# A change to a kernel

A Trainium2 kernel in raw Bass. Each change is traced through the code before it is run; then its result is given, and at the end why.

## The inputs

From the reference program:

~~~python
D_MODEL = 1024
BATCH = 1
SEQ = 256
DEPTH = 2
N_MIXERS = 2
D_FF = 2816
HG_HEADS = 8
HG_KEY = D_MODEL // HG_HEADS
HG_VAL = D_MODEL // HG_HEADS
HG_CHUNK = 64
FOX_HEADS = 16
FOX_HEAD_DIM = D_MODEL // FOX_HEADS
Q_BLOCK = 128
N_HG_LAYERS = (DEPTH + 1) // 2
N_FOX_LAYERS = DEPTH // 2
EPS = 1e-6
MASK_VALUE = -1e30
MIN_GATE = 1e-30
N_A_LAYERS = DEPTH // 2
N_B_LAYERS = DEPTH - N_A_LAYERS
CONV_WIDTH = 3
N_HEADS = 16
N_KV_GROUPS = 4
HEADS_PER_GROUP = N_HEADS // N_KV_GROUPS
HEAD_DIM = D_MODEL // N_HEADS
N_BRANCH = 3
CMP_BLOCK = 32
CMP_STRIDE = 16
CMP_HIDDEN = 2 * HEAD_DIM
SLC_BLOCK = 64
N_SELECT = 16
WINDOW = 512
N_BUCKETS = 32
MAX_EXACT = N_BUCKETS // 2
MAX_DISTANCE = 4096
NEG = -1e30
BIG = 1e30
_drawn_inputs = setup_inputs
def setup_inputs(seed=0):
    out = dict(first_inputs(seed))
    for name, value in second_inputs(seed + 1).items():
        if name != "x":
            out[name + "_2"] = value
    return out
def setup_inputs(seed=0):
    import zlib
    import numpy as np
    out = dict(_drawn_inputs(seed))
    spreads = {}
    factors = {'fox_q_norm_g': 5.418,
     'fox_k_norm_g': 6.003,
     'ffn1_norm_2': 5.656,
     'ffn2_norm_2': 8.0,
     'attn_q_norm_2': 8.0,
     'kv_norm_2': 8.0,
     'k_norm_2': 8.0,
     'cmp_pe_k_2': 8.0,
     'cmp_pe_v_2': 27.456,
     'rel_bias_2': 4.354}
    for name, (base, spread) in spreads.items():
        noise = np.random.default_rng([zlib.crc32(name.encode()), seed]).standard_normal(out[name].shape)
        drawn = base * np.exp(spread * noise) if base else spread * noise
        out[name] = __import__('jax').numpy.asarray(drawn.astype(out[name].dtype))
    for name, factor in factors.items():
        out[name] = (out[name] * factor).astype(out[name].dtype)
    return out
~~~

## The kernel

This version passes the check below. Parts that the changes do not touch are left out, as marked.

~~~python
from contextlib import ExitStack
import numpy as np
import concourse.bass as bass
import concourse.mybir as mybir
from concourse.alu_op_type import AluOpType as ALU
ACT = mybir.ActivationFunctionType
AX = mybir.AxisListType
F32 = mybir.dt.float32
F32R = mybir.dt.float32r
I32 = mybir.dt.int32
P = 128
D = 1024
# ... lines 13 to 42 left out
STAGES = ["ffn", "hgrn", "ffn", "ffn", "fox", "ffn", "ffn", "conv", "ffn", "kv", "ffn", "nsa", "ffn"]
# ... lines 44 to 49 left out
U = [0, 1, 3, 4, 5, 7, 8, 9, 11, 12, 13, 14, 16]
U_HGRN_O, U_FOX_O, U_CONV_Z, U_NSA_O = 2, 6, 10, 15
X = [0, 1, 2, 3, 4, 5, 6, 7, 8, None, 9, 10, 11]
DIAG = {S_HGRN: 0, S_FOX: 1, S_CONV: 2, S_KV: 3, S_NSA: 4}
GAIN = {S_HGRN: G_NORM + 8, S_FOX: G_NORM + 32, S_CONV: G_MIX, S_KV: G_KV, S_NSA: G_MIX + 8}
# ... lines 55 to 61 stand in the diff
    while c < NCH:
        paired = c in PAIRED.get(f, ())
        out.append(("S" if paired else "N", c))
        c += 2 if paired else 1
    return out
B11, B21, T2, T1, T3, B22, T4 = range(7)
A_S1, A_S2, A_S3, A_S4 = range(4)
def _count_operands():
    first, before, used, products = [], [], [], 0
    starts = {N0[S_FFN[f]] + c for f, c in PAIRS}
    for n in range(N_ALL + 1):
        first.append(len(used))
        before.append(products)
# ... lines 75 to 80 left out
    return first, before, used
OPN, PDN, USED = _count_operands()
T3_BY_POOL = [p for p, (f, c) in enumerate(PAIRS) if c != PAIRED[f][0] or f in (2, 4)]
# ... lines 84 to 103 left out
w_hi w_lo prod wo_hi wo_lo second acc narrow_mm
turned scaled xt_hi xt_lo squares ms root rstd diag x_new
# ... lines 106 to 117 left out
b11_in b12_in b21_in b22_in t3_in st_add st_t3 sa_raw ss_hi ss_lo st_cp st_c masks_in
own_act own_dve own_pool
""".split()
class Queue:
    def __init__(self, eng, own=None):
        self.e, self.own, self.n, self.met = eng, own, 0, {}
    def wait_ge(self, sem, value):
        if value > self.met.get(sem.name, 0):
            self.e.wait_ge(sem, value)
            self.met[sem.name] = value
# ... lines 128 to 131 left out
class Memory:
# ... lines 133 to 181 left out
    def area(self, at, *shape, parts=P):
        n = int(np.prod(shape))
# ... lines 184 to 189 left out
    def piece(self, tile, n, half, k=None):
        w, at = self.source[n][1], (OPN[n] + half) % 4
        if k is None:
# ... lines 193 to 196 left out
    def pair_views(self):
        self.up0, self.sa1, self.p1s = self.area(0, CW), self.area(CW, CW), self.area(14336, CW)
# ... lines 199 to 202 left out
        self.silu0 = self.silu_[:].rearrange("p a b -> p (a b)")
# ... lines 204 to 207 left out
    def scaled_x(self, s, t):
        return self.xg0 if t == 0 and S_FFN.index(s) in PAIRED else self.xg
    def h_of(self, f, c, t):
        for a in PAIRED.get(f, ()):
# ... lines 212 to 222 left out
        at = 13312
# ... lines 224 to 323 left out
def sp_program(g, sp):
    plain = [n for n in range(N_ALL) if n not in PAIR_CHUNKS]
    def chunk(i):
        if i == len(plain):
            return
        src, w = g.source[plain[i]]
        for half in range(2):
            if i:
                sp.wait_ge(g.w_lo, 4 * (OPN[plain[i - 1]] + half) + 4)
            for to, view in src(half):
                sp.e.dma_start(to(g.raw[:, half, :, 0:w]), view).then_inc((g.landed0, g.landed1)[half], 16)
    def out(m, dst, src):
        sp.wait_ge(g.wo_lo, 2 * m)
        sp.e.dma_start(dst, src).then_inc(g.landed_out, 16)
    weights = ffn_weights(g.t)
    def block(p, i):
        f, c = PAIRS[p]
        v = weights[f][0].rearrange("(k p) (g n) -> p k g n", p=P, g=2)
        if p:
            op = OPN[N0[S_FFN[PAIRS[p - 1][0]]] + PAIRS[p - 1][1]]
            sp.wait_ge(g.w_lo, 4 * (op + (T1, T3, T4, B22)[i]) + 4)
            sp.wait_ge(g.st_add, 3 * p)
        sp.e.dma_start(g.blocks[i], v[:, i // 2 * 4:i // 2 * 4 + 4, i % 2, c * FC:(c + 2) * FC]).then_inc(
            (g.b11_in, g.b12_in, g.b21_in, g.b22_in)[i], 16)
# ... lines 348 to 352 left out
    chunk(0)
    f, i, p = 0, 0, 0
    for s, kind in enumerate(STAGES):
        if kind == "ffn":
            w_out = weights[f][1].rearrange("(c k p) n -> c p k n", p=P, k=FC // P)
            def w_out_chunk(c):
                if f == 7 and c == 0:
# ... lines 360 to 393 stand in the diff
                    if next_pair_early(p):
                        for which in (0, 1, 3, 2):
                            block(p + 1, which)
# ... lines 397 to 402 stand in the diff
            f += 1
            continue
        if kind in ("fox", "nsa"):
            w, c0, wd, m = ((g.t["fox_w_in"][0], 4 * D, FOX_HEADS, M_FOX) if kind == "fox" else
                            (g.t["attn_w_q_2"][0], D, 3 * NSA_HEADS, M_NSA))
            out(m, g.narrow(g.raw_out, wd), w[:, c0:c0 + wd].rearrange("(k p) n -> p k n", p=P))
        for c in range(CHUNKS[kind]):
            i += 1
            chunk(i)
    o = g.t["out"].rearrange("o (t p) d -> p (o t) d", p=P)
    for t in range(NT):
        for half in range(2):
            cols = slice(half * CW, (half + 1) * CW)
            sp.wait_ge(g.x_new, 4 * X[-1] + 2 * t + half + 1)
            sp.e.dma_start(o[:, t, cols], g.x[:, t, cols]).then_inc(g.stored, 16)
    sp.wait_ge(g.stored, 64)
def conv_z(split):
    return split[:].rearrange("p a b -> p (a b)").rearrange("p (k n) -> p k n", k=KT)
def pe_product(g, pe, n, t, out, u, w=CW, feature_major=False, slot=None, both=False):
# ... lines 422 to 446 left out
    last.then_inc(g.prod, 1)
def act_split(g, act, n, half, k=None):
# ... lines 449 to 451 left out
    if OPN[n] + half >= 4:
        act.wait_ge(g.prod, USED[OPN[n] + half - 4])
    w = g.source[n][1]
    raw = g.raw[:, half, :, 0:w] if k is None else g.raw[:, half, k, 0:w]
    act.e.activation(g.piece(g.wh, n, half, k), raw, ACT.Copy).then_inc(g.w_hi, 4 if k is None else 1)
def dve_split(g, dve, n, half, k=None):
    if n == N_ALL:
        return
    dve.wait_ge(g.w_hi, 4 * (OPN[n] + half) + (4 if k is None else k + 1))
    w = g.source[n][1]
    raw = g.raw[:, half, :, 0:w] if k is None else g.raw[:, half, k, 0:w]
    dve.e.tensor_tensor(g.piece(g.wl, n, half, k), raw, g.piece(g.wh, n, half, k).bitcast(F32),
                        ALU.subtract).then_inc(g.w_lo, 4 if k is None else 1)
def elementwise_chunk(g, q, split, n, read, slot=None, by_tile=False, between=None):
    for t in range(2):
# ... lines 467 to 475 left out
        read(t)
def x_tile(g, t, k):
    return g.x[:, t, k * P:(k + 1) * P]
def pe_wait_x(g, pe, s, t, half):
    before = s - 2 if s > 0 and STAGES[s - 1] == "kv" else s - 1
    if s == 0:
        pe.wait_ge((g.x_in0, g.x_in1)[t], 16)
    elif STAGES[before] == "ffn":
        pe.wait_ge(g.x_new, 4 * X[before] + 2 * t + half + 1)
    else:
        pe.wait_ge(g.x_new, 4 * X[before] + 2 * half + t + 1)
def act_wait_x(g, act, s, t, half):
    before = s - 2 if s > 0 and STAGES[s - 1] == "kv" else s - 1
    if s == 0:
        act.wait_ge((g.x_in0, g.x_in1)[t], 16)
    elif STAGES[before] == "ffn":
        act.wait_ge(g.x_new, 4 * X[before] + 2 * t + half + 1)
    else:
        act.wait_ge(g.x_new, 4 * X[before] + 2 * half + t + 1)
# ... lines 495 to 518 left out
def act_high(g, act, s, t, half):
    act.wait_ge(g.scaled, 4 * S_FFN.index(s) + 2 * t + half + 1)
    act.wait_ge(g.prod, PDN[N0[s]] - (1 if s == S_FFN[6] and t == 0 else 0))
    act.e.activation(g.xt_hi_[:, 4 * half:4 * half + 4, t * P:(t + 1) * P],
                     g.scaled_x(s, t)[:, half, :].rearrange("p (k n) -> p k n", k=4), ACT.Copy).then_inc(g.xt_hi, 4)
def dve_scaled(g, dve, s, t, half, gain):
# ... lines 525 to 527 left out
    dve.wait_ge(g.ss_lo, 4 * len([f for f in PAIRED if S_FFN[f] < s]))
# ... lines 529 to 549 left out
def act_mixer_turn_x(g, act, s):
# ... lines 551 to 554 left out
    act.wait_ge(g.prod, PDN[N0[s]])
# ... lines 556 to 571 left out
def dve_ms(g, dve, s, t):
    dve.wait_ge(g.squares, 4 * R[s] + 2 * t + 2)
    dve.e.tensor_scalar(g.sums[:, t, 2:3], g.sums[:, t, 0:1], 1.0 / D, EPS, ALU.mult, ALU.add).then_inc(g.ms, 1)
# ... lines 575 to 604 left out
def act_turn_o(g, act, u, n, t, half):
    act.wait_ge(g.turned, 4 * turned_before(u) + 2 * t + half + 1)
    act.wait_ge(g.prod, PDN[n] + t + 1)
# ... lines 608 to 614 left out
def early_tile(j, turn):
    if j in (KT + 4, KT + 6):
        turn((j - KT - 4) // 2)
def pe_out(g, pe, s, u, n, both=False, free=None, late_tile=None):
    for c in range(2):
        for t in range(NT):
            if c:
                pe.wait_ge(g.x_new, 4 * X[s] + t + 1)
# ... lines 623 to 629 left out
def dve_out(g, dve, s, n):
    for c in range(2):
        def read(t):
            cols = slice(c * CW, (c + 1) * CW)
            dve.wait_ge(g.prod, PDN[n + c] + t + 1)
            dve.e.tensor_tensor(g.x[:, t, cols], g.bank[t][:], g.x[:, t, cols], ALU.add).then_inc(g.x_new, 1)
        elementwise_chunk(g, dve, dve_split, n + c, read)
def pe_pair(g, pe, f, p, turn, second, q, pending):
    s, c = S_FFN[f], PAIRS[p][1]
    n, u, j = N0[S_FFN[f]] + c, U[S_FFN[f]], list(PAIRED).index(f)
    x = lambda half, t: tuple(v[:, 4 * half:4 * half + 4, t * P:(t + 1) * P] for v in (g.xt_hi_, g.xt_lo_))
    a, y, z = g.bank[0], g.bank[1], g.tr[1]
    def product(bank, of_x, i):
        op = OPN[n] + i
        pe.wait_ge(g.w_lo, 4 * op + 4)
        hi, lo = of_x
        wh, wl, mm = g.wh[:, op % 4], g.wl[:, op % 4], pe.e.matmul
        for k in range(KT // 2):
            mm(bank[:], hi[:, k], wh[:, k], start=k == 0, stop=False)
            mm(bank[:], hi[:, k], wl[:, k], start=False, stop=False)
# ... lines 650 to 656 stand in the diff
    product(z, x(0, 0), B11)
# ... lines 658 to 667 stand in the diff
    product(a, summed(A_S4), B22)
    pe.wait_ge(g.st_c, 7 * p + 3)
    product(z, x(1, 1), T4)
    second(q)
def pe_ffn(g, pe, f, slot=None, chunks=1):
# ... lines 673 to 676 left out
    def turn(c):
        if c == 0 and f == 0:
            pe.wait_ge(g.other_gains, 1)
        if c in PAIRED.get(f, ()):
            pe.wait_ge(g.h, 22 * f + 2 * c + 4)
        for t in range(NT):
            pe.wait_ge(g.h, 22 * f + 2 * c + t + 1)
        pe.wait_ge(g.ht_lo, 12 * f + c)
        for i in range(FC // P):
            for t in range(NT):
                at = i * NT + t
                ins = pe.e.transpose(g.tr[0][:, at * P:(at + 1) * P], g.h_of(f, c, t)[:, i * P:(i + 1) * P], g.ident[:])
        ins.then_inc(g.h_turned, 1)
    def second(c):
        if c == 0 and f == 5:
            pe.wait_ge(g.kv_rows, 1)
        elif c == 0 and f == 6:
            pe.wait_ge(g.kv_gelu, 2)
            pe.wait_ge(g.kv_vc, 1)
            pe.wait_ge(g.kv_kc, 1)
            pe.wait_ge(g.kv_vcb, 2)
        pe.wait_ge(g.ht_lo, 12 * f + c + 1)
        pe.wait_ge(g.wo_lo, 2 * m_of(f, c) + 2)
        for t in range(NT):
            for half in range(2):
                a, cols = 2 * t + half, slice(half * CW, (half + 1) * CW)
                for i in range(FC // P):
                    at = i * NT + t
                    mm, o = pe.e.matmul, g.accs[a][:]
                    mm(o, g.hth[:, at, :], g.oh[:, i, cols], start=(c == 0 and i == 0), stop=False)
                    mm(o, g.hth[:, at, :], g.ol[:, i, cols], start=False, stop=False)
                    ins = mm(o, g.htl[:, at, :], g.oh[:, i, cols], start=False, stop=False)
        ins.then_inc(g.second, 2)
    before, pending, all_units = None, None, units(f)
    for at, (form, c) in enumerate(all_units):
        after = all_units[at + 1][0] if at + 1 < len(all_units) else None
        if form == "S":
            pe_pair(g, pe, f, PAIRS.index((f, c)), turn, second, c - 1, pending)
            before, pending = form, None
            continue
        slot_c = (lambda j, c=c: slot(2 * KT * c + j)) if slot and c < chunks else None
        if before == "S" and after is None:
            turn(c - 2)
        for t in range(NT):
            if slot_c:
                slot_c(t * KT)
            if before == "S":
                pe.wait_ge(g.st_c, 7 * PAIRS.index((f, c - 2)) + 6 - t)
# ... lines 725 to 727 left out
            if t == 0 and c:
                if before == "S" and after is None:
                    second(c - 2)
                    turn(c - 1)
                elif before == "S":
                    turn(c - 2)
                else:
                    if pending is not None:
                        second(pending)
                    turn(c - 1)
        if before == "S" and after is None:
            pending = None
        elif before == "S":
            second(c - 2)
            turn(c - 1)
            pending = c - 1
        elif after == "S":
            pending = c - 1
        elif 0 < c < NCH - 1:
            second(c - 1)
            pending = None
        before = form
    for c in (NCH - 2, NCH - 1):
        for i in range(FC // P):
# ... lines 752 to 766 left out
            if c == NCH - 1:
                continue
            ins.then_inc(g.second, 1)
# ... lines 770 to 779 left out
def act_block(g, act, p, i):
    f, c = PAIRS[p]
    op = OPN[N0[S_FFN[f]] + c] + i
    if i in (B11, B21, B22):
        act.wait_ge({B11: g.b11_in, B21: g.b21_in, B22: g.b22_in}[i], 16 * (p + 1))
    elif i == T3:
        wait_t3(g, act, p)
    else:
        act.wait_ge(g.st_add, 3 * p + {T2: 1, T4: 2, T1: 3}[i])
    act.wait_ge(g.prod, USED[op - 4])
    act.e.activation(g.wh[:, op % 4], g.block_of(i), ACT.Copy).then_inc(g.w_hi, 4)
def dve_block(g, dve, p, i):
    f, c = PAIRS[p]
    op = OPN[N0[S_FFN[f]] + c] + i
    dve.wait_ge(g.w_hi, 4 * op + 4)
    dve.e.tensor_tensor(g.wl[:, op % 4], g.block_of(i), g.wh[:, op % 4].bitcast(F32), ALU.subtract).then_inc(g.w_lo, 4)
def dve_block_sum(g, dve, p, i):
# ... lines 797 to 799 left out
    if i == T3:
# ... lines 801 to 804 left out
        dve.e.tensor_tensor(b12, b12, b22, ALU.add).then_inc(g.st_t3, 1)
    elif i == T2:
        wait_t3(g, dve, p)
        dve.wait_ge(g.w_lo, 4 * (op + B11) + 4)
        dve.e.tensor_tensor(b11, b11, b12, ALU.add).then_inc(g.st_add, 1)
    elif i == T4:
        dve.wait_ge(g.w_lo, 4 * (op + B21) + 4)
        dve.wait_ge(g.st_add, 3 * p + 1)
        dve.e.tensor_tensor(b21, b21, b11, ALU.add).then_inc(g.st_add, 1)
    else:
        dve.wait_ge(g.b22_in, 16 * (p + 1))
        dve.wait_ge(g.w_lo, 4 * (op + T2) + 4)
        dve.wait_ge(g.st_add, 3 * p + 2)
        dve.e.tensor_tensor(b11, b11, b22, ALU.subtract).then_inc(g.st_add, 1)
def pool_pairs(g, pool, f):
    w = ffn_weights(g.t)[f][0].rearrange("(k p) (g n) -> p k g n", p=P, g=2)
    for p, (owner, c) in enumerate(PAIRS):
        if owner == f and p in T3_BY_POOL:
            pool.wait_ge(g.b12_in, 16 * (p + 1))
# ... lines 824 to 835 stand in the diff
    s, j = S_FFN[f], list(PAIRED).index(f)
    a11, a12, a21, a22 = g.xg0[:, 0, :], g.xg0[:, 1, :], g.xg[:, 0, :], g.xg[:, 1, :]
    dve.wait_ge(g.scaled, 4 * f + 4)
    dve.wait_ge(g.xt_lo, 16 * U[s] + 16)
    if i == A_S1:
        dve.wait_ge(g.ss_lo, 4 * j)
        dve.e.tensor_tensor(g.sa1, a22, a21, ALU.subtract).then_inc(g.sa_raw, 1)
    elif i == A_S2:
        dve.wait_ge(g.sa_raw, 4 * j + 1)
        dve.e.scalar_tensor_tensor(a22, g.sa1, -1.0, a11, ALU.mult, ALU.subtract).then_inc(g.sa_raw, 1)
    elif i == A_S3:
        dve.wait_ge(g.sa_raw, 4 * j + 2)
        dve.e.tensor_tensor(a21, a11, a21, ALU.subtract).then_inc(g.sa_raw, 1)
    else:
        dve.wait_ge(g.sa_raw, 4 * j + 3)
        dve.e.scalar_tensor_tensor(a12, a12, -1.0, a22, ALU.mult, ALU.subtract).then_inc(g.sa_raw, 1)
def act_ffn(g, act, f, slot=None, first=None, loads=None, chunks=1):
# ... lines 853 to 861 left out
    def used_out(c):
        if c:
            act.wait_ge(g.second, 20 * f + 2 * c)
# ... lines 865 to 867 left out
    def turn(c):
        act.wait_ge(g.h_turned, 12 * f + c + 1)
        used_out(c)
        act.e.activation(g.hth[:], g.tr[0][:].rearrange("p (i n) -> p i n", n=P), ACT.Copy).then_inc(g.ht_hi, 1)
    def weights_out(c):
        act.wait_ge(g.landed_out, 16 * (m_of(f, c) + 1))
        used_out(c)
        act.e.activation(g.oh[:], g.raw_out[:], ACT.Copy).then_inc(g.wo_hi, 2)
# ... lines 876 to 883 stand in the diff
            act.wait_ge(g.silu, 22 * PAIRS[p - 1][0] + 2 * PAIRS[p - 1][1] + 4)
        act.e.activation(g.p1s, g.tr[1][:], ACT.Copy).then_inc(g.st_cp, 1)
        act_block(g, act, p, T3)
        act.wait_ge(g.st_c, 7 * p + 1)
        act.wait_ge(g.rstd, 2 * R[s] + 1)
        act.e.activation(g.silu0, g.silu0, ACT.Silu, scale=g.rstd_[:, 0:1]).then_inc(g.silu, 2)
        act_block(g, act, p, B22)
        act_block(g, act, p, T4)
        act_split(g, act, n + 2, 0)
        turn(q)
        weights_out(q)
        act_split(g, act, n + 2, 1)
        act.wait_ge(g.st_c, 7 * p + 7)
# ... lines 897 to 899 left out
        act.e.activation(g.sq[:], g.p1s, ACT.Silu, scale=g.rstd_[:, 1:2]).then_inc(g.silu, 2)
    before, pending, all_units = None, None, units(f)
    for at, (form, c) in enumerate(all_units):
        after = all_units[at + 1][0] if at + 1 < len(all_units) else None
        def read(t):
            act.wait_ge(g.prod, PDN[n0 + c] + t + 1)
            act.wait_ge(g.rstd, 2 * R[s] + t + 1)
            act.wait_ge(g.h, 22 * f + 2 * (c - 1) + t + 1 + (before == "S" and t == 0))
            act.e.activation(g.silu_[:, t, :], g.bank[t][:, 0:FC], ACT.Silu,
                             scale=g.rstd_[:, t:t + 1]).then_inc(g.silu, 1)
        def beside(j):
            slot(2 * KT * c + j)
            if c and j == 1:
                weights_out(c - 1)
        slot_c = beside if slot and c < chunks else None
        if form == "S":
            pair(PAIRS.index((f, c)), c - 1, pending)
            pending = None
# ... lines 918 to 935 stand in the diff
            if after is None and before == "S":
                turn(c - 2)
                weights_out(c - 2)
            elif before == "S":
                weights_out(c - 2)
            else:
                turn(pending)
                weights_out(pending)
            act_split(g, act, n0 + c + 1, 0)
            read(0)
            if after is not None and before == "S":
                turn(c - 2)
                pending = c - 1
            else:
                turn(c - 1)
                weights_out(c - 1)
                pending = None
            act_split(g, act, n0 + c + 1, 1)
            read(1)
        else:
            if c and not slot_c:
                weights_out(c - 1)
            elementwise_chunk(g, act, act_split, n0 + c, read, slot_c, by_tile=bool(slot_c),
                              between=(lambda: turn(c - 1)) if c else None)
        before = form
    c = NCH - 1
    for i in range(FC // P):
        act.wait_ge(g.second, 20 * f + 18 + i + 1)
# ... lines 964 to 968 left out
def dve_ffn(g, dve, f, slot=None, first=None, chunks=1):
# ... lines 970 to 976 left out
    def turn(c):
        dve.wait_ge(g.ht_hi, 12 * f + c + 1)
        dve.e.tensor_tensor(g.htl[:], g.tr[0][:].rearrange("p (i n) -> p i n", n=P), g.hth[:].bitcast(F32),
                            ALU.subtract).then_inc(g.ht_lo, 1)
    def weights_out(c):
        dve.wait_ge(g.wo_hi, 2 * m_of(f, c) + 2)
        dve.e.tensor_tensor(g.ol[:], g.raw_out[:], g.oh[:].bitcast(F32), ALU.subtract).then_inc(g.wo_lo, 2)
# ... lines 984 to 1002 stand in the diff
        dve.wait_ge(g.h_turned, 12 * f + (0 if first_one else PAIRS[p - 1][1] + 2))
        dve.e.tensor_tensor(g.up0, z[:], g.p1s, ALU.add).then_inc(g.st_c, 1)
        dve_block(g, dve, p, T4)
        dve_split(g, dve, n + 2, 0)
        turn(q)
        weights_out(q)
        dve.wait_ge(g.prod, PDN[n] + 5)
        dve.wait_ge(g.st_c, 7 * p + 3)
        dve.e.scalar_tensor_tensor(g.up1, y[:], -1.0, g.up0, ALU.mult, ALU.subtract).then_inc(g.st_c, 1)
        dve.e.tensor_tensor(g.p1s, y[:], g.p1s, ALU.add).then_inc(g.st_c, 1)
        dve_split(g, dve, n + 2, 1)
        dve.wait_ge(g.prod, PDN[n] + 6)
        dve.wait_ge(g.st_c, 7 * p + 4)
        dve.e.scalar_tensor_tensor(g.up0, a[:], -1.0, g.up0, ALU.mult, ALU.subtract).then_inc(g.st_c, 1)
        dve.wait_ge(g.silu, 22 * f + 2 * c + 2)
        dve.wait_ge(g.st_c, 7 * p + 6)
        dve.wait_ge(g.rstd, 2 * R[s] + 2)
        dve.e.scalar_tensor_tensor(g.up0, g.up0, g.rstd_[:, 0:1], g.silu0, ALU.mult, ALU.mult).then_inc(g.h, 2)
        dve.wait_ge(g.prod, PDN[n] + 7)
        dve.e.tensor_tensor(g.p1s, z[:], g.p1s, ALU.add).then_inc(g.st_c, 1)
        dve.wait_ge(g.silu, 22 * f + 2 * c + 4)
        dve.e.scalar_tensor_tensor(g.up1, g.up1, g.rstd_[:, 1:2], g.sq[:], ALU.mult, ALU.mult).then_inc(g.h, 2)
    before, pending, all_units = None, None, units(f)
    for at, (form, c) in enumerate(all_units):
        after = all_units[at + 1][0] if at + 1 < len(all_units) else None
        def read(t):
            dve.wait_ge(g.silu, 22 * f + 2 * c + t + 1)
            dve.wait_ge(g.h_turned, 12 * f + (c - 2 if before == "S" else c))
            dve.wait_ge(g.rstd, 2 * R[s] + t + 1)
            dve.e.scalar_tensor_tensor(g.h_[:, t, :], g.bank[t][:, FC:2 * FC], g.rstd_[:, t:t + 1], g.silu_[:, t, :],
                                       ALU.mult, ALU.mult).then_inc(g.h, 1)
        def beside(j):
            slot(2 * KT * c + j)
            if c and j == 1:
                weights_out(c - 1)
        slot_c = beside if slot and c < chunks else None
        if form == "S":
            pair(PAIRS.index((f, c)), c - 1, pending)
            pending = None
# ... lines 1042 to 1065 stand in the diff
                turn(c - 2)
                weights_out(c - 2)
            elif before == "S":
                weights_out(c - 2)
            else:
                turn(pending)
                weights_out(pending)
            dve_split(g, dve, n0 + c + 1, 0)
            read(0)
            if after is not None and before == "S":
                turn(c - 2)
                pending = c - 1
            else:
                turn(c - 1)
                weights_out(c - 1)
                pending = None
            dve_split(g, dve, n0 + c + 1, 1)
            read(1)
# ... lines 1084 to 1094 stand in the diff
        dve.wait_ge(g.wo_hi, 2 * m_of(f, c) + i + 1)
        dve.e.tensor_tensor(g.ol[:, i], g.raw_out[:, i], g.oh[:, i].bitcast(F32), ALU.subtract).then_inc(g.wo_lo, 1)
        dve.wait_ge(g.ht_hi, 12 * f + c + i + 1)
        pair_ = slice(i * NT, (i + 1) * NT)
        dve.e.tensor_tensor(g.htl[:, pair_], g.tr[i][:, 0:T].rearrange("p (i n) -> p i n", n=P),
                            g.hth[:, pair_].bitcast(F32), ALU.subtract).then_inc(g.ht_lo, 1)
    for t in range(NT):
        for half in range(2):
            cols, a = slice(half * CW, (half + 1) * CW), 2 * t + half
            dve.wait_ge(g.acc, 4 * f + a + 1)
            dve.e.scalar_tensor_tensor(g.x[:, t, cols], g.accs[a][:], 0.5, g.x[:, t, cols], ALU.mult,
                                       ALU.add).then_inc(g.x_new, 1)
def pool_conv(g, pool):
    for i in range(4):
        pool.wait_ge(g.x_new, 4 * X[S_CONV - 1] + i + 1)
# ... lines 1110 to 1124 left out
def act_conv(g, act):
# ... lines 1126 to 1130 left out
    for c in range(6):
        def read(t):
            if c < 2:
                n = 2 * c + t
                act.wait_ge(g.prod, PDN[n0 + c] + t + 1)
                act.e.activation(g.cv_uu[:, 2 * n:2 * n + 2, 2:], g.bank[t][:].rearrange("p (f n) -> p f n", f=2),
                                 ACT.Copy).then_inc(g.cv_c, 1)
            elif c >= 4 and (c, t) != (4, 0):
                z_high(2 * (c - 4) + t - 1)
        elementwise_chunk(g, act, act_split, n0 + c, read)
    z_high(3)
    act_out(g, act, n0 + 6)
def dve_conv(g, dve):
# ... lines 1144 to 1150 left out
    for c in range(6):
        def read(t):
            n = 2 * (c % 2) + t
            pair, banked = slice(2 * n, 2 * n + 2), g.bank[t][:].rearrange("p (f n) -> p f n", f=2)
            if c in (2, 3):
                dve.wait_ge(g.prod, PDN[n0 + c] + t + 1)
# ... lines 1157 to 1160 left out
                for k in range(2 * n, 2 * n + 2):
# ... lines 1162 to 1164 left out
                    at = dve.step(dve.e.scalar_tensor_tensor(y[:, k], u[:, k, 1:T + 1], tap[1], y[:, k], ALU.mult, ALU.add))
                    dve.wait_ge(g.own_dve, at)
                    dve.e.scalar_tensor_tensor(y[:, k], u[:, k, 2:T + 2], tap[2], y[:, k], ALU.mult,
                                               ALU.add).then_inc(g.cv_y, 1)
            elif c in (4, 5):
                dve.wait_ge(g.prod, PDN[n0 + c] + t + 1)
# ... lines 1171 to 1174 left out
        elementwise_chunk(g, dve, dve_split, n0 + c, read)
    z_low(3)
    dve_out(g, dve, S_CONV, n0 + 6)
def pool_hgrn(g, pool):
    pool.wait_ge(g.h_turned, PAIRED[0][-1] + 2)
# ... lines 1180 to 1260 left out
def act_hgrn(g, act):
# ... lines 1262 to 1293 left out
    for c in range(8):
        def read(t):
            i = c % 2
            n = 2 * i + t
            act.wait_ge(g.prod, PDN[n0 + c] + t + 1)
            src = g.bank[t][:].rearrange("p (f n) -> p f n", f=2)
            if c < 2:
                act.e.activation(g.prods[1][:, 2 * n:2 * n + 2], src, ACT.Sigmoid).then_inc(g.hg_sig, 1)
                act.e.activation(g.hg_kk[:, 2 * n:2 * n + 2], src, ACT.Sigmoid, scale=-1.0).then_inc(g.hg_sig, 1)
            elif c < 4:
                act.e.activation(g.hg_qq[:, 2 * n:2 * n + 2], src, ACT.Silu).then_inc(g.hg_silu, 1)
            elif c < 6:
                act.e.activation(g.hg_vv[:, t, i * CW:(i + 1) * CW], g.bank[t][:], ACT.Copy).then_inc(g.hg_v, 1)
            else:
                act.e.activation(g.hg_gate[:, t, i * CW:(i + 1) * CW].rearrange("p (h d) -> p h d", h=4),
                                 g.bank[t][:].rearrange("p (h d) -> p h d", h=4), ACT.Silu).then_inc(g.hg_silu_g, 1)
        elementwise_chunk(g, act, act_split, n0 + c, read, (lambda j: beside(c, j)) if c >= 4 else None,
# ... lines 1311 to 1314 left out
def dve_hgrn(g, dve):
# ... lines 1316 to 1356 left out
    def values(grp, t):
        a = 2 * grp + t
        dve.wait_ge(g.hg_sq, a + 1)
        dve.e.tensor_reduce(sums[:, 4 * a:4 * a + 4], g.sq[:].rearrange("p (h d) -> p h d", h=4), AX.X,
                            ALU.add).then_inc(g.hg_rec, 1)
    def roots():
        dve.wait_ge(g.hg_rec, 4)
        at = dve.step(dve.e.tensor_scalar(ms, sums, 1.0 / P, EPS, ALU.mult, ALU.add))
# ... lines 1365 to 1386 left out
    for c in range(8):
        def read(t):
            i = c % 2
            n = 2 * i + t
            if c < 2:
                dve.wait_ge(g.lower_bound, 1)
                f_ = prods[1][:, 2 * n:2 * n + 2]
                for f in range(2):
                    h = 2 * n + f
                    lb, om = g.lbs[:, 0, h:h + 1], g.lbs[:, 1, h:h + 1]
                    dve.wait_ge(g.hg_sig, 2 * n + 1)
                    at = dve.step(dve.e.tensor_scalar(prods[1][:, h], prods[1][:, h], om, lb, ALU.mult, ALU.add))
                    dve.wait_ge(g.hg_sig, 2 * n + 2)
                    dve.e.tensor_scalar(kk[:, h], kk[:, h], om, None, ALU.mult).then_inc(g.hg_k, 1)
                dve.wait_ge(g.own_dve, at)
                dve.e.tensor_scalar(f_, f_, MIN_GATE, None, ALU.max).then_inc(g.hg_f, 1)
            elif c == 7:
                if t == 0:
                    gate(0, 0)
                gate(1, t)
        elementwise_chunk(g, dve, dve_split, n0 + c, read, (lambda j: beside(c, j)) if c >= 4 else None,
# ... lines 1408 to 1434 left out
def dve_head_squares(g, dve, j, heads):
# ... lines 1436 to 1438 left out
    dve.wait_ge(g.own_dve, dve.step(dve.e.tensor_reduce(
        ss, g.sq[:, 0:heads * DH].rearrange("p (h d) -> p h d", h=heads), AX.X, ALU.add)))
    dve.wait_ge(g.own_dve, dve.step(dve.e.tensor_scalar(ms, ss, 1.0 / DH, EPS, ALU.mult, ALU.add)))
# ... lines 1442 to 1455 left out
def fx_parts(i, stack, scores, turn, values):
    time, half = i // 2, i % 2
    for do, lag in ((values, 5), (turn, 4)) if half == 0 else ((scores, 2), (stack, 0)):
# ... lines 1459 to 1468 left out
def act_fox_loads(g, act):
    for i in range(4):
        act.wait_ge(g.x_new, 4 * X[S_FFN[2]] + i + 1)
# ... lines 1472 to 1475 left out
def pool_fox(g, pool):
    for i in range(4):
        pool.wait_ge(g.x_new, 4 * X[S_FFN[2]] + i + 1)
    pool.e.memset(g.fx_ones, 1.0).then_inc(g.fx_set, 1)
def pe_fox(g, pe):
# ... lines 1481 to 1527 left out
        for at in range(0, 3 * P, P):
# ... lines 1529 to 1542 left out
    def beside(c, j):
        i = fx_part(c, j)
        if i is not None:
# ... lines 1546 to 1574 left out
def act_fox(g, act):
# ... lines 1576 to 1596 left out
    for c in range(4):
        def read(t):
            j = 2 * c + t
            if j:
                act_head_root(g, act, J_FOX + j - 1, 8)
            act.wait_ge(g.prod, PDN[n0 + c] + t + 1)
            act_head_squares(g, act, J_FOX + j, fx_first(g, c, t)[:], 8)
            if j == 2:
                zeros()
            elif j == 4:
                forget()
            elif j == 6:
                sums_high()
        elementwise_chunk(g, act, act_split, n0 + c, read)
# ... lines 1611 to 1620 left out
        at = 0 if h % 2 else T
# ... lines 1622 to 1638 left out
    def beside(c, j):
        i = fx_part(c, j)
        if i is not None:
# ... lines 1642 to 1648 left out
    for c in range(4, 8):
        def read(t):
            i, bank = c % 2, fx_bank(g, 2 * (c - 4) + t)[:]
            act.wait_ge(g.prod, PDN[n0 + c] + t + 1)
            if c < 6:
                act.e.activation(g.fx_vv[:, t, i * CW:(i + 1) * CW], bank, ACT.Copy).then_inc(g.fx_v, 1)
            else:
                act.e.activation(g.fx_gate[:, t, i * CW:(i + 1) * CW], bank,
                                 ACT.Copy if (c, t) == (6, 0) else ACT.Sigmoid).then_inc(g.fx_g, 1)
# ... lines 1658 to 1661 left out
def dve_fox(g, dve):
# ... lines 1663 to 1668 left out
    dve.e.tensor_tensor(g.fx_pick, g.ident[:, 0:H], g.ident[:, DH:DH + H], ALU.add).then_inc(g.fx_select, 1)
    z, e = g.fx_zz, g.fx_e
    def sums():
# ... lines 1672 to 1677 left out
        dve.e.tensor_tensor_scan(g.fx_nc[0:H], g.fx_ones[0:H], z, 0.0, ALU.mult, ALU.add).then_inc(g.fx_nct, 1)
# ... lines 1679 to 1690 left out
    for c in range(4):
        def read(t):
            j = 2 * c + t
            if j:
                scale(j - 1)
            if j == 4:
                dve.wait_ge(g.narrow_mm, 1)
                dve.wait_ge(g.arena_in, 32)
                dve.e.tensor_scalar(z, g.accs[0][0:H, 0:T], g.fx_bf, None, ALU.add).then_inc(g.fx_z, 1)
            dve_head_squares(g, dve, J_FOX + j, 8)
            if j == 5:
                sums()
            elif j == 7:
                sums_low()
# ... lines 1705 to 1715 left out
        at = 0 if h % 2 else T
# ... lines 1717 to 1754 left out
    for c in range(4, 8):
        def read(t):
            if c == 7:
                gate(t, 1)
# ... lines 1759 to 1762 left out
def pool_kv(g, pool):
    t = g.t
    for i in range(4):
        pool.wait_ge(g.x_new, 4 * X[S_FFN[5] - 1] + i + 1)
# ... lines 1767 to 1776 left out
    for kv, w in enumerate((t["cmp_w1_k_2"], t["cmp_w1_v_2"])):
        pool.wait_ge(g.prod, PDN[N0[S_FFN[5]] + 3 + kv])
# ... lines 1779 to 1785 left out
def pool_positions(g, pool):
    pool.wait_ge(g.compress_in, 16 * 4)
    pool.wait_ge(g.other_gains, 1)
    for q in range(16):
        o = g.pe_w1[q % 2]
        col = g.gains[:, G_PE + 2 * q:G_PE + 2 * q + 2].unsqueeze(2).to_broadcast([P, 2, P])
        at = pool.step(pool.e.tensor_tensor(o, g.w1[:, 2 * q:2 * q + 2], col, ALU.mult))
        pool.wait_ge(g.own_pool, at)
        if q == 0:
            at = pool.step(pool.e.tensor_tensor(g.pe_sum, o[:, 0], o[:, 1], ALU.add))
# ... lines 1796 to 1868 left out
def act_kv(g, act):
    n0 = N0[S_KV]
    act_mixer_turn_x(g, act, S_KV)
    for c in range(3):
        def read(t):
            j = 2 * (c - 1) + t
            if c == 0:
                act.wait_ge(g.prod, PDN[n0] + t + 1)
# ... lines 1877 to 1888 left out
            act.wait_ge(g.prod, PDN[n0 + c] + t + 1)
# ... lines 1890 to 1893 left out
def dve_kv(g, dve):
    n0 = N0[S_KV]
    dve_mixer_turn_x(g, dve, S_KV)
    for c in range(3):
        def read(t):
            j = 2 * (c - 1) + t
            if c == 0:
                return
            if j == 2:
                for half in range(2):
                    dve_scaled(g, dve, S_FFN[6], 0, half, FFN_GAIN[6])
            if j == 3:
                for half in range(2):
                    dve_low(g, dve, S_FFN[6], 0, half)
            dve_head_squares(g, dve, J_KV + j, GROUPS)
            if j == 3:
                for half in range(2):
                    dve_scaled(g, dve, S_FFN[6], 1, half, FFN_GAIN[6])
            if j >= 2:
                dve.wait_ge(g.hr_turned, j - 1)
            dve_head_scale(g, dve, J_KV + j, g.bank[t][:, 0:GROUPS * DH], GROUPS, [g.dup[:, t, :, i, :] for i in range(2)])
# ... lines 1915 to 1975 left out
def dve_compress_slot(g, dve, j):
    n = NC_CMP
    if j == 21:
# ... lines 1979 to 1983 left out
        dve.wait_ge(g.own_dve, dve.step(dve.e.tensor_scalar(ms, ss, 1.0 / DH, EPS, ALU.mult, ALU.add)))
# ... lines 1985 to 2007 left out
    at = time - lag
# ... lines 2009 to 2043 left out
def pe_nsa(g, pe):
# ... lines 2045 to 2050 left out
    def query(a, t, k, bank):
# ... lines 2052 to 2057 left out
        if (t, k) == (1, KT - 1):
            ins.then_inc(g.prod, 1)
# ... lines 2060 to 2105 left out
    def turn(h):
        for t in range(NT):
            pe.wait_ge(g.ns_exp, 2 * h + t + 1)
            pe.wait_ge(g.ns_pt, 2 * (h - 1) + t + 1)
            if h == 0:
                pe.wait_ge(g.ns_gates, 1)
            if h >= 8:
                pe.wait_ge(g.ns_cpt, 1)
            n = (t + 1) * P
            for br in range(2):
                for b in range(t + 1):
                    ins = pe.e.transpose(turned[t][:, br * n + b * P:br * n + (b + 1) * P],
                                         g.ns_p[h % 2][t][:, br, b * P:(b + 1) * P], g.ident[:])
            ins.then_inc(g.ns_turned, 1)
# ... lines 2120 to 2164 left out
    def out_k(i, k):
# ... lines 2166 to 2173 left out
        if k == KT - 1:
            ins.then_inc(g.prod, 1)
# ... lines 2176 to 2206 left out
def act_nsa(g, act):
# ... lines 2208 to 2211 left out
    def heads(j, bank):
        act.wait_ge(g.prod, PDN[n0] + j + 1)
# ... lines 2214 to 2244 left out
    def turn(h):
        for t in range(NT):
            act.wait_ge(g.ns_turned, 2 * h + t + 1)
            act.wait_ge(g.ns_pv, h)
            act.e.activation(g.ns_pt_[t].rearrange("p b n -> p (b n)"), (g.tr[0], g.accs[2])[t][:, 0:2 * (t + 1) * P],
                             ACT.Copy).then_inc(g.ns_pt, 1)
# ... lines 2251 to 2257 left out
    def turn_o(half, banks):
        for t in range(NT):
            act.wait_ge(g.turned, 4 * turned_before(U_NSA_O) + 2 * half + t + 1)
            act.wait_ge(g.prod, PDN[n0 + 1] + 2)
# ... lines 2262 to 2294 left out
def dve_nsa(g, dve):
# ... lines 2296 to 2326 left out
    def scores(h):
        for t in range(NT):
# ... lines 2329 to 2332 left out
            for br in range(2):
                dve.e.tensor_tensor_reduce(s[:, br], g.accs[t][:, br * n:(br + 1) * n], g.tb[:, h, T - n:T], -1.0, -NEG,
                                           ALU.add, ALU.min, g.ns_nm[:, t, br, h:h + 1]).then_inc(g.ns_s, 1)
# ... lines 2336 to 2338 left out
        dve.e.tensor_tensor(g.ns_c[:, :, h % 8, :], g.accs[0][:, T:T + NT * NB_CMP].rearrange("p (t n) -> p t n", t=NT),
                            g.cb[:, :, h], ALU.add).then_inc(g.ns_csc, 1)
# ... lines 2341 to 2350 left out
    def c_softmax(half):
        mx = g.ns_cmax
        dve.wait_ge(g.ns_csc, 8 * half + 8)
        dve.wait_ge(g.own_dve, dve.step(dve.e.tensor_reduce(mx, g.ns_c, AX.X, ALU.max)))
        dve.e.tensor_tensor(g.ns_c, g.ns_c, mx.unsqueeze(3).to_broadcast([P, NT, 8, NB_CMP]),
                            ALU.subtract).then_inc(g.ns_csub, 1)
    def c_gates(half):
        sm, hs = g.ns_csum, slice(8 * half, 8 * half + 8)
        dve.wait_ge(g.ns_cexp, half + 1)
        dve.wait_ge(g.own_dve, dve.step(dve.e.tensor_reduce(sm, g.ns_c, AX.X, ALU.add)))
        dve.wait_ge(g.own_dve, dve.step(dve.e.reciprocal(sm, sm)))
        for t in range(NT):
            at = dve.step(dve.e.scalar_tensor_tensor(sm[:, t], sm[:, t], g.rowmask[:, t:t + 1], gates[:, t, hs, 0],
# ... lines 2364 to 2367 left out
    def c_values(h0, h1, banks):
        dve.wait_ge(g.ns_o, h1)
        for t in range(NT):
            cols = tmp[:, t, h0 * DH:h1 * DH]
            dve.wait_ge(g.ns_cpv, 2 * (h0 // 8) + t + 1)
            dve.e.tensor_tensor(cols, banks[t][:, h0 % 8 * DH:((h1 - 1) % 8 + 1) * DH], cols, ALU.add).then_inc(g.ns_co, 1)
# ... lines 2374 to 2410 left out
    def add(i, bank):
        c, t = i // 2, i % 2
        cols = slice(c * CW, (c + 1) * CW)
        dve.wait_ge(g.prod, PDN[n0 + 2] + i + 1)
        dve.e.tensor_tensor(g.x[:, t, cols], bank[:], g.x[:, t, cols], ALU.add).then_inc(g.x_new, 1)
# ... lines 2416 to 2420 left out
def pool_nsa(g, pool):
    pool.wait_ge(g.kv_cb, NT)
    for h in range(NSA_HEADS):
        ob = g.ob[:, h % 2]
        pool.wait_ge(g.ns_ob, h + 1)
        pool.e.tensor_tensor(g.ns_tmp[:, :, h * DH:(h + 1) * DH], ob[:, :, 0, :], ob[:, :, 1, :],
                             ALU.add).then_inc(g.ns_o, 1)
# ... lines 2428 to 2478 left out
def dve_gains_slot(g, dve, j):
    if j == 15:
# ... lines 2481 to 2489 left out
        dve.e.tensor_scalar(om, lb, -1.0, 1.0, ALU.mult, ALU.add).then_inc(g.lower_bound, 1)
# ... lines 2491 to 2617 left out
~~~

## The check

Each version is built for the chip and then run in the instruction-level simulator with its race detector on. The run must end, and the outputs must be finite and agree with the reference within bounds. A version can fail by a data race, a semaphore race, a deadlock, NaN or inf, wrong values, a read of memory that it has not written, or a refusal by the build. The simulator fills memory that was never written with NaN and refuses most reads of bytes that still belong to an earlier tile. The race detector takes semaphore waits and drains, with what follows from them, as order. Queue order serves between TensorE's matmuls and transposes, except in the row-tile case below; on another engine it does not order a compute instruction's write after an earlier compute instruction's read, whatever the distance. It also counts as data races, when nothing orders them, two engines on one PSUM bank and 32-partition quadrant, reads included; two matmuls from different row tiles of one tiling mode into one bank and quadrant; and two Pool instructions in which different Q7 cores both read or both write the same 16 partitions, the cores being counted from each operand's start partition. A wait on an engine's compute instruction covers its earlier compute instructions. Most reads of SBUF or PSUM bytes last written under another tensor's name are refused, padding included.

## Change 1, to the kernel above

~~~diff
--- before.py
+++ after.py
@@ -55,7 +55,7 @@
 BY_K = (S_HGRN, S_CONV, S_KV)
 R = [s - (s > S_KV) for s in range(len(STAGES))]
 M_FOX, M_NSA = 3 * NCH, 7 * NCH + 1
-PAIRED = {f: (2, 5, 8) for f in (0, 1, 2, 3, 4, 7)}
+PAIRED = {f: (2, 5, 8) if f else (4, 7) for f in (0, 1, 2, 3, 4, 7)}
 PAIRS = [(f, c) for f in range(8) for c in PAIRED.get(f, ())]
 def units(f):
     out, c = [], 0
@@ -360,34 +360,10 @@
                     sp.wait_ge(g.ns_turned, 2 * NSA_HEADS)
                 out(m_of(f, c), g.raw_out[:], w_out[c])
             here = p < len(PAIRS) and PAIRS[p][0] == f and not (p and next_pair_early(p - 1))
-            if here:
-                if s:
-                    sp.wait_ge(g.x_new, 4 * X[s - 1] + 1)
-                block(p, 0)
-                block(p, 1)
             todo, all_units = 0, units(f)
             for at, (form, c) in enumerate(all_units):
                 before = all_units[at - 1][0] if at else None
-                after = all_units[at + 1][0] if at + 1 < len(all_units) else None
-                if form == "N":
-                    if before == "S":
-                        i += 1
-                        chunk(i)
-                        w_out_chunk(c - 1)
-                        todo = c
-                        continue
-                    if c == 0 and after == "S":
-                        w_out_chunk(0)
-                        todo = 1
-                    while todo < c:
-                        w_out_chunk(todo)
-                        todo += 1
-                    if c == 0 and here:
-                        block(p, 3)
-                        block(p, 2)
-                    i += 1
-                    chunk(i)
-                else:
+                if form == "S":
                     while todo < c:
                         w_out_chunk(todo)
                         todo += 1
@@ -397,6 +373,27 @@
                     w_out_chunk(c)
                     todo = c + 1
                     p += 1
+                    continue
+                i += 1
+                if before == "S":
+                    chunk(i)
+                    w_out_chunk(c - 1)
+                    todo = c
+                    continue
+                while todo < c:
+                    w_out_chunk(todo)
+                    todo += 1
+                chunk(i)
+                if here and f == 0 and c in (1, 2):
+                    for which in ((0, 1), (3, 2))[c - 1]:
+                        block(p, which)
+                elif c == 0 and 2 in PAIRED.get(f, ()):
+                    w_out_chunk(0)
+                    todo = 1
+                    if here:
+                        sp.wait_ge(g.x_new, 4 * X[s - 1] + 1)
+                        for which in (0, 1, 3, 2):
+                            block(p, which)
             while todo < NCH:
                 w_out_chunk(todo)
                 todo += 1
@@ -650,7 +647,7 @@
             last = mm(bank[:], lo[:, k], wh[:, k], start=False, stop=k == KT // 2 - 1)
         last.then_inc(g.prod, 1)
     def summed(i):
-        pe.wait_ge(g.ss_lo, 4 * j + i + 1)
+        pe.wait_ge(g.ss_lo, 4 * j + (2, 1, 3, 4)[i])
         return g.sah[i], g.sal[i]
     pe.wait_ge(g.xt_lo, 16 * u + 16)
     pe.wait_ge(g.st_c, 7 * p)
@@ -658,10 +655,13 @@
     pe.wait_ge(g.h, 22 * f + 2 * q + 2)
     product(y, x(1, 0), B21)
     turn(q)
+    if c == PAIRED[f][0]:
+        second(pending)
     product(a, summed(A_S2), T2)
     pe.wait_ge(g.st_cp, p + 1)
     product(z, summed(A_S1), T1)
-    second(pending)
+    if c != PAIRED[f][0]:
+        second(pending)
     pe.wait_ge(g.st_c, 7 * p + 1)
     product(y, summed(A_S3), T3)
     pe.wait_ge(g.st_c, 7 * p + 2)
@@ -824,12 +824,12 @@
             pool.e.dma_start(g.blocks[1], w[:, KT // 2:, 1, c * FC:(c + 2) * FC], accum_op=ALU.add).then_inc(g.t3_in, 16)
 def act_x_sum(g, act, f, i):
     j = list(PAIRED).index(f)
-    act.wait_ge(g.sa_raw, 4 * j + i + 1)
+    act.wait_ge(g.sa_raw, 4 * j + 4)
     act.wait_ge(g.prod, PDN[N0[S_FFN[f]]])
     act.e.activation(g.sah[i], g.sa_raw_of(i).rearrange("p (k n) -> p k n", k=KT // 2), ACT.Copy).then_inc(g.ss_hi, 1)
 def dve_x_sum(g, dve, f, i):
     j = list(PAIRED).index(f)
-    dve.wait_ge(g.ss_hi, 4 * j + i + 1)
+    dve.wait_ge(g.ss_hi, 4 * j + (2, 1, 3, 4)[i])
     dve.e.tensor_tensor(g.sal[i], g.sa_raw_of(i).rearrange("p (k n) -> p k n", k=KT // 2), g.sah[i].bitcast(F32),
                         ALU.subtract).then_inc(g.ss_lo, 1)
 def dve_x_add(g, dve, f, i):
@@ -876,8 +876,9 @@
     def pair(p, q, pending):
         c, n = PAIRS[p][1], N0[s] + PAIRS[p][1]
         act_block(g, act, p, T2)
-        turn(pending)
-        weights_out(pending)
+        if c != PAIRED[f][0]:
+            turn(pending)
+            weights_out(pending)
         act_block(g, act, p, T1)
         act.wait_ge(g.prod, PDN[n] + 1)
         if p:
@@ -918,18 +919,23 @@
         elif after == "S":
             p = PAIRS.index((f, c + 1))
             act_block(g, act, p, B11)
-            if pending is not None:
+            if before == "S":
+                weights_out(c - 2)
+                act_block(g, act, p, B21)
+                read(0)
+                turn(c - 2)
+            elif c + 1 == PAIRED[f][0]:
+                weights_out(c - 1)
+                read(0)
+                act_block(g, act, p, B21)
+                turn(c - 1)
+                for i in (A_S2, A_S1, A_S3, A_S4):
+                    act_x_sum(g, act, f, i)
+            else:
                 turn(pending)
                 weights_out(pending)
-            elif before == "S":
-                weights_out(c - 2)
-            act_block(g, act, p, B21)
-            read(0)
-            if before == "S":
-                turn(c - 2)
-            if c == PAIRED[f][0] - 1:
-                for i in range(4):
-                    act_x_sum(g, act, f, i)
+                act_block(g, act, p, B21)
+                read(0)
             read(1)
             pending = c - 1
         elif pending is not None or before == "S":
@@ -984,19 +990,32 @@
     def pair(p, q, pending):
         c, n, first_one = PAIRS[p][1], N0[s] + PAIRS[p][1], PAIRS[p][1] == PAIRED[f][0]
         a, y, z = g.bank[0], g.bank[1], g.tr[1]
+        def gate0():
+            dve.wait_ge(g.prod, PDN[n] + 2)
+            dve.wait_ge(g.st_cp, p + 1)
+            dve.wait_ge(g.h, 22 * f + 2 * q + 2)
+            dve.e.tensor_tensor(g.silu0, y[:], g.p1s, ALU.add).then_inc(g.st_c, 1)
         dve_block(g, dve, p, T2)
-        dve_block_sum(g, dve, p, T1)
-        turn(pending)
-        weights_out(pending)
-        dve_block(g, dve, p, T1)
-        dve.wait_ge(g.prod, PDN[n] + 2)
-        dve.wait_ge(g.st_cp, p + 1)
-        dve.wait_ge(g.h, 22 * f + 2 * q + 2)
-        dve.e.tensor_tensor(g.silu0, y[:], g.p1s, ALU.add).then_inc(g.st_c, 1)
+        if first_one:
+            dve_x_sum(g, dve, f, A_S2)
+            dve_block_sum(g, dve, p, T4)
+            gate0()
+            dve_block_sum(g, dve, p, T1)
+            dve_x_sum(g, dve, f, A_S1)
+            dve_block(g, dve, p, T1)
+            dve_x_sum(g, dve, f, A_S3)
+        else:
+            dve_block_sum(g, dve, p, T1)
+            turn(pending)
+            weights_out(pending)
+            dve_block(g, dve, p, T1)
+            gate0()
         dve_block(g, dve, p, T3)
         dve.wait_ge(g.prod, PDN[n] + 3)
         dve.wait_ge(g.st_c, 7 * p + 1)
         dve.e.tensor_tensor(g.p1s, a[:], g.p1s, ALU.add).then_inc(g.st_c, 1)
+        if first_one:
+            dve_x_sum(g, dve, f, A_S4)
         dve_block(g, dve, p, B22)
         dve.wait_ge(g.prod, PDN[n] + 4)
         dve.wait_ge(g.st_c, 7 * p + 2)
@@ -1042,24 +1061,30 @@
         elif after == "S":
             p = PAIRS.index((f, c + 1))
             dve_block(g, dve, p, B11)
-            if pending is not None:
-                turn(pending)
-                weights_out(pending)
-            dve_block_sum(g, dve, p, T3)
-            dve_block_sum(g, dve, p, T2)
-            dve_block(g, dve, p, B21)
-            if before == "S":
-                weights_out(c - 2)
-                dve_block_sum(g, dve, p, T4)
-                turn(c - 2)
+            if c + 1 == PAIRED[f][0]:
+                weights_out(c - 1)
                 read(0)
+                dve_block(g, dve, p, B21)
+                turn(c - 1)
+                dve_block_sum(g, dve, p, T3)
+                read(1)
+                dve_block_sum(g, dve, p, T2)
             else:
-                read(0)
-                dve_block_sum(g, dve, p, T4)
-            if c == PAIRED[f][0] - 1:
-                for i in range(4):
-                    dve_x_sum(g, dve, f, i)
-            read(1)
+                if before != "S":
+                    turn(pending)
+                    weights_out(pending)
+                dve_block_sum(g, dve, p, T3)
+                dve_block_sum(g, dve, p, T2)
+                dve_block(g, dve, p, B21)
+                if before == "S":
+                    weights_out(c - 2)
+                    dve_block_sum(g, dve, p, T4)
+                    turn(c - 2)
+                    read(0)
+                else:
+                    read(0)
+                    dve_block_sum(g, dve, p, T4)
+                read(1)
             pending = c - 1
         elif pending is not None or before == "S":
             if after is None and before == "S":
@@ -1084,11 +1109,11 @@
         else:
             if c and not slot_c:
                 weights_out(c - 1)
+            if c == 0 and f in PAIRED:
+                for i in (A_S1, A_S2, A_S3, A_S4):
+                    dve_x_add(g, dve, f, i)
             elementwise_chunk(g, dve, dve_split, n0 + c, read, slot_c, by_tile=bool(slot_c),
                               between=(lambda: turn(c - 1)) if c else None)
-            if c == 0 and f in PAIRED:
-                for i in range(4):
-                    dve_x_add(g, dve, f, i)
         before = form
     c = NCH - 1
     for i in range(FC // P):
~~~

### Trace

1. The hunks, in order.
 - `PAIRED`: f=0 now pairs (4, 7) and the other paired f keep (2, 5, 8). This moves `PAIRS`, `PAIR_CHUNKS` and the pair index p.
 - `sp_program`: reorders `block`, `chunk` and `w_out_chunk`. It touches `blocks`, `raw`, `raw_out`, `b11_in`..`b22_in` and `landed_out`.
 - `pe_pair`: `summed` waits `ss_lo` by (2, 1, 3, 4), and the first pair runs `second(pending)` before T2.
 - `act_x_sum` / `dve_x_sum`: new `sa_raw` and `ss_hi` counts, with order S2, S1, S3, S4.
 - ACT `pair`: the first pair skips `turn(pending)` and `weights_out(pending)`.
 - ACT unit before a pair: new order, with the x sums issued there.
 - DVE `pair`: new `gate0`; the first pair gets x sums, the T4 sum, `gate0`, the T1 sum and block T1.
 - DVE unit before a pair: new order, with the T4 sum gone for the first pair.
 - DVE chunk 0: the four `dve_x_add` calls move ahead of `elementwise_chunk`.

2. Units for f=0. 2816 columns at FC=256 give NCH=11, so `units(0)` = N0 N1 N2 N3 S4 N6 S7 N9 N10. The other paired f give N0 N1 S2 N4 S5 N7 S8 N10. The plain chunks of f=0 are 0, 1, 2, 3, 6, 9 and 10.

3. SP for f=0, p=0.
 - N0 issues chunk(1).
 - N1 issues w_out 0, chunk(2), and blocks 0 and 1.
 - N2 issues w_out 1, chunk(3), and blocks 3 and 2.
 - N3 issues w_out 2 and chunk(4), which is plain[4] = chunk 6. It waits for chunk 3's split, done in N2.
 - S4 starts with w_out 3, which waits for the split of w_out 2, done in N3.

 With p=0, `block` has no wait. All four blocks are issued before anything in N3 needs B11, so SP reaches the pair.

4. Does N9 after S7, with N10 behind it, keep its counts? On PE, N9 runs `turn(7)`, `second(7)`, `turn(8)` and sets pending = 8; N10 runs `second(8)` and `turn(9)`. On ACT, N9 runs `weights_out(7)` and `turn(7)` with pending 8; N10 runs `turn(8)`, `weights_out(8)`, `turn(9)` and `weights_out(9)`. `used_out(9)` needs `second` at 18, which `second(8)` gives. On SP, N10 issues w_out 9 once `weights_out(8)` is done. The counts close.

5. x sums. ACT issues S2, S1, S3, S4, so `ss_hi` reaches 1 after S2 and 2 after S1. `(2, 1, 3, 4)[i]` gives S1→2 and S2→1, which agrees. DVE issues S2, S1, S3, S4 inside the pair, so `ss_lo` follows the same order and PE's `summed` matches. ACT waits `sa_raw` at 4j+4, raised by the four adds in chunk 0. The adds wait `scaled` and `xt_lo`. The lines at the head of `dve_ffn` that lead up to them are left out, as is the layout that decides what else lies in `sa1`. Nothing can be claimed there.

6. The unit before the first pair (f=0, c=3, p=0). ACT runs block B11, `weights_out(2)`, `read(0)`, block B21, `turn(2)`, four x sums, `read(1)`. DVE runs block B11, `weights_out(2)`, `read(0)`, block B21, `turn(2)`, the T3 sum, `read(1)`, the T2 sum. DVE `read(0)` needs `h_turned` 3. PE issues `turn(2)` after N3's t=0 product, needing only chunk 2's `h` and `ht_lo` 2. That moves. After this unit `st_add` = 1, from the T2 sum; the T4 sum no longer happens here.

7. PE in the first pair. Product B11 into `tr[1]`, product B21 into bank 1, `turn(3)`, then `second(2)`, which needs `ht_lo` 3 and `weights_out(2)`, both done in N3. So prod reaches PDN+2. T2 then needs the T2 block's `w_lo` and `ss_lo` 1. PE does not stop before T1, which needs `st_cp` 1 and the T1 block's `w_lo`.

8. ACT in the first pair, p=0: `act_block(g, act, p, T2)` waits `st_add` 1, which is met. The turn and weights are skipped. Next comes `act_block(g, act, p, T1)`, whose wait is `act.wait_ge(g.st_add, 3 * p + {T2: 1, T4: 2, T1: 3}[i])`, that is `st_add` ≥ 3. Only after it comes `act.e.activation(g.p1s, g.tr[1][:], ACT.Copy).then_inc(g.st_cp, 1)`. The hunk leaves that order as it was.

9. DVE in the first pair: block T2, x sum S2, then `dve_block_sum(g, dve, p, T4)`. The T4 sum waits the `w_lo` of B21 and `st_add` 1, then raises `st_add` to 2. Next is `gate0()`, with `dve.wait_ge(g.st_cp, p + 1)`, that is `st_cp` ≥ 1. `dve_block_sum(g, dve, p, T1)` comes after it, and its final branch is the third `st_add` increment.

10. Can either wait be met another way? `st_add` is incremented in the three branches of `dve_block_sum` (T2, T4, T1), one each, all on DVE. Pool's path for T3 raises `t3_in`, and the DVE T3 sum raises `st_t3`. So at `gate0` the value is 2. `st_cp` is incremented by the `p1s` copy alone among the printed lines, and that copy stands behind ACT's T1 block.
 - ACT waits for `st_add` 3, which DVE gives after `gate0`.
 - DVE waits for `st_cp` 1, which ACT gives after its T1 block.

 The Trainium skill describes the ScalarE and VectorE queues as strict FIFO, so neither engine can pass its blocked instruction. The old order ran the T1 sum ahead of the gate instruction, and the non-first branch still does. The cycle closes only in the `first_one` branch.

11. Does `Queue.met` drop either wait? It skips a wait for a value above 0 only if an equal or larger value was already waited on. At p=0, `st_cp` 1 and `st_add` 3 are both new, so both waits are issued. PE cannot help: T1 needs `st_cp` 1 as well, so it stops too.

12. Remaining places. In the `first_one` branch the T1 sum waits `b22_in`, the `w_lo` of T2 and `st_add` 2, all available, so only `gate0` blocks it. The later x sums and `A_S4` are not reached. Pool's wait `PAIRED[0][-1] + 2` becomes 9, which covers `turn(8)`.

13. Weighing. The earlier-placed adds in chunk 0 touch memory whose layout is unseen, so a race there is only possible. The ACT/DVE cycle at the first pair of f=0 holds on every schedule: ACT at `st_add` ≥ 3, DVE at `st_cp` ≥ 1, PE behind both. The forecast is a deadlock in the first pair of the first FFN.

Verdict before the run: it deadlocks (chance of passing: 3 in 100).

### Result

The version deadlocked.

~~~text
DeadlockException: Deadlock detected!
simulate(): machine quiescent with 5 timeline(s) still parked — deadlock:
  Core 0: ACT waits for DVE, DVE waits for ACT.
  Core 0: ACT is stuck at I-1183 (EventSemaphore, just before kernel.py:790): st_add (Sem245) is 2 and must be >= 3. DVE I-4047 (TensorTensor, kernel.py:818) would add 1, but comes 3 instructions after I-4043, where DVE is stuck; 48 more instructions would add to it.
  Core 0: DVE is stuck at I-4043 (EventSemaphore, just before kernel.py:997): st_cp (Sem250) is 0 and must be >= 1. ACT I-1186 (Activation, kernel.py:886) would add 1, but comes 2 instructions after I-1183, where ACT is stuck; 16 more instructions would add to it.
  Core 0: SP is stuck at I-89 (EventSemaphore, just before kernel.py:346): w_lo (Sem114) is 44 and must be >= 48. DVE I-4051 (TensorTensor, kernel.py:795) would add 4, but comes 6 instructions after I-4043, where DVE is stuck; 363 more instructions would add to it.
  Core 0: PL is stuck at I-873 (DMACopy, kernel.py:824): b12_in (Sem241) is 16 and must be >= 32. SP I-92 (DMACopy, kernel.py:346) would add 16, but comes 2 instructions after I-89, where SP is stuck; 15 more instructions would add to it.
  Core 0: PE is stuck at I-7902 (EventSemaphore, just before kernel.py:645): st_cp (Sem250) is 0 and must be >= 1. ACT I-1186 (Activation, kernel.py:886) would add 1, but comes 2 instructions after I-1183, where ACT is stuck; 16 more instructions would add to it.
~~~

## Trying a fix

Step 10 found this cycle. In the message ACT is stuck with `st_add` 2 of 3 and DVE with `st_cp` 0 of 1. The T1 sum must precede `gate0()`, as in the other branch; this keeps ACT's printed order unchanged.

~~~diff
--- before.py
+++ after.py
@@ -1000,6 +1000,6 @@
             dve_x_sum(g, dve, f, A_S2)
             dve_block_sum(g, dve, p, T4)
+            dve_block_sum(g, dve, p, T1)
             gate0()
-            dve_block_sum(g, dve, p, T1)
             dve_x_sum(g, dve, f, A_S1)
             dve_block(g, dve, p, T1)
~~~

The T1 sum needs `b22_in`, the T2 block's `w_lo` and `st_add` 2, none of which depends on `st_cp`. It raises `st_add` to 3, ACT splits T1 and copies `p1s`, and `gate0` proceeds. The counts stay the same. What remains open is the part of change 1 that never ran: x sums moved past the `p1s` copy, adds moved ahead of chunk 0, and buffers whose layout is left out. A race there is possible, but the printed waits look complete. Chance of passing: 80 in 100.

The patched version passed the check.

The run confirms that the cycle is gone and that nothing it hid fails the check; the patched version was not run on a chip. The patch cures the fault but gives up `gate0()` ahead of the T1 sum. Copying `p1s` before ACT's T1 block would break the same cycle. The forecast lists the "adds moved ahead of chunk 0" as never run, but those of f=0 precede the stuck DVE wait.

## Why change 1 failed

The Trainium skill on PSUM calls the ScalarE and VectorE queues strict FIFO, so an increment that stands behind an unmet wait on its own engine cannot come. Before the change the same ACT order was safe, because DVE ran the T1 sum before the instruction that waits for `st_cp`. A chip would hang too, by that rule; not run.

The trace in hindsight. The trace's forecast was right. Steps 8 to 10 decided it, and step 11 rightly showed that `met` drops neither wait and that PE stops at T1.

Steps 5 and 13 left open the earlier `dve_x_add` calls, resting on a left-out layout. The patched version leaves those calls in place and passed, so the simulator met no race there. Step 4's counts for the N9 and N10 units also stand in the patched version.

To carry over. When a change moves a wait on one in-order engine ahead of an increment that another engine needs, list the other engine's order too, and check that the increment it owes in return does not stand behind its own wait. Do this for each branch separately, as here only the first-pair branch closed the cycle.
